# A change to a kernel

A Trainium2 kernel in Tile. Each change is traced through the code before it is run; then its result is given, and at the end why.

## The inputs

From the reference program:

~~~python
D_MODEL = 1024
BATCH = 1
SEQ = 1024
DEPTH = 1
EPS = 1e-6
CONV_WIDTH = 4
N_BRANCHES = 3
GMLP_WIDTH = D_MODEL
GMLP_GROUPS = 8
GMLP_GROUP_DIM = GMLP_WIDTH // GMLP_GROUPS
GMLP_CHUNK = 128
LRU_WIDTH = D_MODEL
LRU_HEADS = 8
LRU_HEAD_DIM = LRU_WIDTH // LRU_HEADS
LRU_C = 8.0
SSD_WIDTH = D_MODEL
SSD_HEAD_DIM = 64
SSD_HEADS = SSD_WIDTH // SSD_HEAD_DIM
SSD_GROUPS = 4
SSD_HEADS_PER_GROUP = SSD_HEADS // SSD_GROUPS
SSD_STATE = 128
SSD_CHUNK = 128
SSD_CONV_DIM = SSD_WIDTH + 2 * SSD_GROUPS * SSD_STATE
MLP_HIDDEN = 4 * D_MODEL
GMLP_IN = 2 * GMLP_WIDTH
LRU_IN = 2 * LRU_WIDTH
SSD_IN = SSD_WIDTH + SSD_CONV_DIM + SSD_HEADS
GATE_IN = N_BRANCHES * D_MODEL
D_IN = GMLP_IN + LRU_IN + SSD_IN + GATE_IN
SPLIT_POINTS = (GMLP_IN,
                GMLP_IN + LRU_IN,
                GMLP_IN + LRU_IN + SSD_WIDTH,
                GMLP_IN + LRU_IN + SSD_WIDTH + SSD_CONV_DIM,
                GMLP_IN + LRU_IN + SSD_IN)
~~~

The reference program's inputs, by name, type and shape:

~~~text
x: float32 [1, 1024, 1024]
norm_mix_g: float32 [1, 1024]
w_in: float32 [1, 1024, 10256]
b_gate: float32 [1, 3, 1024]
gmlp_ln_g: float32 [1, 1024]
gmlp_ln_b: float32 [1, 1024]
gmlp_w_s: float32 [1, 8, 128, 128]
gmlp_b_s: float32 [1, 8, 128]
lru_conv_w: float32 [1, 4, 1024]
lru_conv_b: float32 [1, 1024]
lru_w_r: float32 [1, 8, 128, 128]
lru_b_r: float32 [1, 1024]
lru_w_i: float32 [1, 8, 128, 128]
lru_b_i: float32 [1, 1024]
lru_lambda: float32 [1, 1024]
ssd_conv_w: float32 [1, 4, 2048]
ssd_conv_b: float32 [1, 2048]
ssd_dt_bias: float32 [1, 16]
ssd_a_log: float32 [1, 16]
ssd_d: float32 [1, 16]
ssd_norm_g: float32 [1, 1024]
w_branch_a: float32 [1, 1024, 1024]
w_branch_b: float32 [1, 1024, 1024]
w_branch_c: float32 [1, 1024, 1024]
w_out: float32 [1, 1024, 1024]
norm_mlp_g: float32 [1, 1024]
w_mlp_up: float32 [1, 1024, 4096]
w_mlp_down: float32 [1, 4096, 1024]
final_norm_g: float32 [1024]
~~~

## The kernel

This version passes the check below.

~~~python
from contextlib import ExitStack
import concourse.bass as bass
import concourse.tile as tile
from concourse import mybir
from concourse._compat import with_exitstack
from concourse.masks import make_identity
F32 = mybir.dt.float32
F32R = mybir.dt.float32r
AF = mybir.ActivationFunctionType
ALU = mybir.AluOpType
P = 128
T = 1024
D = 1024
KD = D // P
NCH = T // P
HF = 512
EPS = 1e-6
GELU_C = 0.044715
GELU_S = 0.7978845608028654
C_U, C_V, C_XB, C_GATE, C_Z, C_XBC, C_DT, C_G = 0, 1024, 2048, 3072, 4096, 5120, 7168, 7184
VBLOCKS = ((678, 346, True), (0, 340, False), (340, 338, False))
AHEAD = 2
@with_exitstack
def trunk_kernel(ctx: ExitStack, tc: tile.TileContext, x, norm_mix_g, w_in, b_gate, gmlp_ln_g, gmlp_ln_b,
                 gmlp_w_s, gmlp_b_s, lru_conv_w, lru_conv_b, lru_w_r, lru_b_r, lru_w_i, lru_b_i, lru_lambda,
                 ssd_conv_w, ssd_conv_b, ssd_dt_bias, ssd_a_log, ssd_d, ssd_norm_g,
                 w_branch_a, w_branch_b, w_branch_c, w_out, norm_mlp_g, w_mlp_up, w_mlp_down,
                 final_norm_g, out):
    nc = tc.nc
    x, w_in, b_gate, out = x[0], w_in[0], b_gate[0], out[0]
    w_out, w_up, w_dn = w_out[0], w_mlp_up[0], w_mlp_down[0]
    base = ctx.enter_context(tc.tile_pool(name="base", bufs=1))
    wp = ctx.enter_context(tc.tile_pool(name="w", bufs=6))
    rawp = ctx.enter_context(tc.tile_pool(name="raw", bufs=2))
    small = ctx.enter_context(tc.tile_pool(name="small", bufs=1))
    mainp = ctx.enter_context(tc.tile_pool(name="mainps", bufs=2, space=bass.MemoryType.PSUM))
    auxp = ctx.enter_context(tc.tile_pool(name="auxps", bufs=4, space=bass.MemoryType.PSUM))
    dram = ctx.enter_context(tc.tile_pool(name="scratch", bufs=1, space=bass.MemoryType.DRAM))
    mixers = ExitStack()
    const = mixers.enter_context(tc.tile_pool(name="const", bufs=1))
    lrup = mixers.enter_context(tc.tile_pool(name="lruw", bufs=1))
    halfp = mixers.enter_context(tc.tile_pool(name="half", bufs=16))
    pools = [mixers.enter_context(tc.tile_pool(name="act", bufs=16))]
    xp = mixers.enter_context(tc.tile_pool(name="xn", bufs=16))
    uid = [0]
    def nm(s):
        uid[0] += 1
        return f"{s}_{uid[0]}"
    def act(shape=(P, T), dt=F32):
        return pools[0].tile(list(shape), dt, tag="act", name=nm("a"))
    def half_(shape=(P, HF), dt=F32):
        return halfp.tile(list(shape), dt, tag="half", name=nm("h"))
    def aux():
        return auxp.tile([P, HF], F32, tag="aux", name=nm("aux"))
    def sm(n, tag, dt=F32, bufs=None):
        return small.tile([P, n], dt, tag=tag, name=nm(tag), bufs=bufs)
    tt = nc.vector.tensor_tensor
    stt = nc.vector.scalar_tensor_tensor
    ts = nc.vector.tensor_scalar
    actv = nc.scalar.activation
    mm = nc.tensor.matmul
    def hsl(h):
        return slice(h * HF, h * HF + HF)
    g_row = act()
    rows = []
    for c in range(4):
        t = act()
        nc.sync.dma_start(out=t, in_=x[c * P:(c + 1) * P, :])
        if c == 0:
            nc.scalar.dma_start(out=g_row, in_=norm_mix_g[0].partition_broadcast(P))
        rows.append(t)
    ident = base.tile([P, P], F32, name="ident")
    make_identity(nc, ident)
    ones = const.tile([P, P], F32, name="ones")
    nc.vector.memset(ones, 1.0)
    tri = const.tile([P, P], F32, name="tri")
    nc.gpsimd.affine_select(out=tri, in_=ones, pattern=[[1, P]], compare_op=ALU.is_ge, fill=0.0,
                            base=0, channel_multiplier=-1)
    neg = const.tile([P, P], F32, name="neg")
    ts(out=neg, in0=tri, scalar1=-1.0, scalar2=3.0e38, op0=ALU.add, op1=ALU.mult)
    eps_t = base.tile([P, 2], F32, name="eps_t")
    nc.vector.memset(eps_t[:, 0:1], EPS)
    nc.vector.memset(eps_t[:, 1:2], 4.0 * EPS)
    def rsqrt_small(dst, v, scale, e_ap, e):
        n = v.shape[-1]
        s = sm(8, "rsq_s", bufs=2)[:, :n]
        actv(s, v, AF.Sqrt, scale=scale, bias=e_ap)
        r = sm(8, "rsq_r", bufs=2)[:, :n]
        nc.vector.reciprocal(out=r, in_=s)
        ve = sm(8, "rsq_v", bufs=2)[:, :n]
        ts(out=ve, in0=v, scalar1=scale, scalar2=e, op0=ALU.mult, op1=ALU.add)
        q = sm(8, "rsq_q", bufs=2)[:, :n]
        tt(out=q, in0=r, in1=r, op=ALU.mult)
        tt(out=q, in0=q, in1=ve, op=ALU.mult)
        ts(out=q, in0=q, scalar1=-0.5, scalar2=1.5, op0=ALU.mult, op1=ALU.add)
        tt(out=dst, in0=r, in1=q, op=ALU.mult)
    def row_rms(row, junk):
        ssum = sm(1, "ssum", bufs=2)
        actv(junk, row, AF.Square, accum_out=ssum)
        rs = sm(1, "rs", bufs=2)
        rsqrt_small(rs, ssum, 1.0 / D, eps_t[:, 0:1], EPS)
        return rs
    def split(dst_hi, dst_lo, src, eng=None):
        actv(dst_hi, src, AF.Copy)
        (eng or nc.vector).tensor_tensor(out=dst_lo, in0=src, in1=dst_hi.bitcast(F32), op=ALU.subtract)
    class Pairs:
        def __init__(self, new):
            self.t, self.new = {}, new
        def tile(self, part, half, kp):
            if (part, half, kp) not in self.t:
                self.t[part, half, kp] = self.new((P, 4, 2, P), F32R)
            return self.t[part, half, kp]
        def rhs(self, part, k, half):
            return self.tile(part, half, k // 2)[:, :, k % 2, :]
        def tok(self, part, k, c):
            return self.tile(part, c // 4, k // 2)[:, c % 4, k % 2, :]
    class Whole:
        def __init__(self, hi, lo):
            self.p = (hi, lo)
        def rhs(self, part, k, half):
            return self.p[part][k][:, hsl(half)]
    def norm_rows(row, g):
        xn = act()
        rs = row_rms(row, xn)
        stt(out=xn, in0=row, scalar=rs, in1=g, op0=ALU.mult, op1=ALU.mult)
        return xn
    def transpose_rows(xn, c, dst):
        for q in range(2):
            ps = aux()
            for i in range(4):
                k = q * 4 + i
                nc.tensor.transpose(out=ps[:, i * P:(i + 1) * P], in_=xn[:, k * P:(k + 1) * P], identity=ident)
            for kp in range(2):
                pv = ps[:, kp * 256:kp * 256 + 256].rearrange("p (k l) -> p k l", k=2)
                h_ = dst.tile(0, c // 4, q * 2 + kp)[:, c % 4]
                actv(h_, pv, AF.Copy)
                tt(out=dst.tile(1, c // 4, q * 2 + kp)[:, c % 4], in0=pv, in1=h_.bitcast(F32), op=ALU.subtract)
    def w_pair(in_w):
        if not in_w:
            return act((P, 2, HF), F32R), act((P, 2, HF), F32R)
        return [wp.tile([P, 2, HF], F32R, tag="w", name=nm("wb")) for _ in range(2)]
    def v_weights(bi):
        c0, n, has_dt = VBLOCKS[bi]
        nt = n + (16 if has_dt else 0)
        out_ = []
        for k2 in range(4):
            raw = rawp.tile([P, 2, HF], F32, tag="raw", name=nm("raw"))
            rsl = slice(k2 * 256, k2 * 256 + 256)
            nc.sync.dma_start(out=raw[:, :, :n], in_=w_in[rsl, C_V + c0:C_V + c0 + n].rearrange("(k p) e -> p k e", p=P))
            if has_dt:
                nc.sync.dma_start(out=raw[:, :, n:nt], in_=w_in[rsl, C_DT:C_DT + 16].rearrange("(k p) e -> p k e", p=P))
            if bi == 1:
                hi, lo = w_pair(k2 < 3)
                split(hi[:, :, :nt], lo[:, :, :nt], raw[:, :, :nt])
                out_ += [(hi[:, k, :nt], lo[:, k, :nt]) for k in range(2)]
            else:
                for k in range(2):
                    hi, lo = half_(dt=F32R), half_(dt=F32R)
                    split(hi[:, :nt], lo[:, :nt], raw[:, k, :nt])
                    out_.append((hi[:, :nt], lo[:, :nt]))
        return out_
    X = Pairs(lambda shape, dt_: xp.tile(list(shape), dt_, tag="xn", name=nm("xn")))
    wv0 = None
    for c in range(NCH):
        xn = norm_rows(rows[c], g_row)
        transpose_rows(xn, c, X)
        if c == 0:
            wv0 = v_weights(0)
        if c < 4:
            t = act()
            nc.sync.dma_start(out=t, in_=x[(c + 4) * P:(c + 5) * P, :])
            rows.append(t)
    def columns(name, parts):
        n = sum(a.shape[0] for a in parts)
        rws = const.tile([n, P], F32, name=name + "_r")
        r = 0
        for a in parts:
            nc.gpsimd.dma_start(out=rws[r:r + a.shape[0], :], in_=a)
            r += a.shape[0]
        ps = aux()
        nc.tensor.transpose(out=ps[:, :n], in_=rws[:n, :], identity=ident[:n, :n])
        cols = const.tile([P, n], F32, name=name)
        nc.vector.tensor_copy(out=cols, in_=ps[:, :n])
        return cols
    def rows_of(a):
        return a.rearrange("(n p) -> n p", p=P)
    def softplus(dst, v):
        n = v.shape[-1]
        buf = half_()
        na, z, z2, p = (buf[:, i * P:i * P + n] for i in range(4))
        stt(out=na, in0=v, scalar=-1.0, in1=v, op0=ALU.mult, op1=ALU.min)
        actv(na, na, AF.Exp)
        ts(out=z, in0=na, scalar1=2.0, scalar2=None, op0=ALU.add)
        nc.vector.reciprocal(out=z, in_=z)
        tt(out=z, in0=na, in1=z, op=ALU.mult)
        tt(out=z2, in0=z, in1=z, op=ALU.mult)
        ts(out=p, in0=z2, scalar1=2.0 / 17, scalar2=2.0 / 15, op0=ALU.mult, op1=ALU.add)
        for m in (13, 11, 9, 7, 5, 3, 1):
            tt(out=p, in0=p, in1=z2, op=ALU.mult)
            ts(out=p, in0=p, scalar1=2.0 / m, scalar2=None, op0=ALU.add)
        tt(out=p, in0=p, in1=z, op=ALU.mult)
        stt(out=dst, in0=v, scalar=0.0, in1=p, op0=ALU.max, op1=ALU.add)
    def gelu2(dst, ps, w):
        sq = act()[:, :w]
        actv(sq, ps, AF.Square)
        stt(out=sq, in0=sq, scalar=1.0 / GELU_C, in1=ps, op0=ALU.add, op1=ALU.mult)
        actv(sq, sq, AF.Tanh, scale=GELU_S * GELU_C)
        stt(out=dst, in0=sq, scalar=1.0, in1=ps, op0=ALU.add, op1=ALU.mult)
    dtb = const.tile([P, 16], F32, name="dtb")
    nc.gpsimd.dma_start(out=dtb, in_=ssd_dt_bias[0].partition_broadcast(P))
    al = const.tile([P, 16], F32, name="al")
    nc.gpsimd.dma_start(out=al, in_=ssd_a_log[0].partition_broadcast(P))
    dtr = const.tile([P, NCH, 16], F32, name="dtr")
    v2 = [act() for _ in range(NCH)]
    def v_block(bi, wk):
        c0, n, has_dt = VBLOCKS[bi]
        nt = n + (16 if has_dt else 0)
        for c in range(NCH):
            ps = aux()
            i = 0
            for k in range(KD):
                for a, w in ((0, 0), (0, 1), (1, 0)):
                    mm(ps[:, :nt], X.tok(a, k, c), wk[k][w], start=(i == 0), stop=(i == 3 * KD - 1))
                    i += 1
            gelu2(v2[c][:, c0:c0 + n], ps[:, :n], n)
            if has_dt:
                tt(out=dtr[:, c, :], in0=ps[:, n:nt], in1=dtb, op=ALU.add)
    wv1 = v_weights(1)
    v_block(0, wv0)
    va = columns("va", [b_gate.rearrange("k (n p) -> (k n) p", p=P), rows_of(gmlp_ln_g[0]), rows_of(gmlp_ln_b[0]),
                        rows_of(lru_conv_b[0]), rows_of(lru_b_r[0]), rows_of(lru_b_i[0]), rows_of(lru_lambda[0]),
                        rows_of(ssd_norm_g[0]), rows_of(ssd_conv_b[0]),
                        lru_conv_w[0].rearrange("k (n p) -> (k n) p", p=P)])
    BG, LNG, LNB, LCB, LBR, LBI, LAM, SNG, SCB, LCW = 0, 24, 32, 40, 48, 56, 64, 72, 80, 96
    vb = columns("vb", [ssd_conv_w[0].rearrange("k (n p) -> (k n) p", p=P)])
    vh = const.tile([P, P], F32, name="vh")
    ts(out=vh, in0=va, scalar1=0.5, scalar2=None, op0=ALU.mult)
    scw = const.tile([P, 64], F32, name="scw")
    ts(out=scw, in0=vb, scalar1=0.5, scalar2=None, op0=ALU.mult)
    dt = const.tile([P, NCH, 16], F32, name="dt")
    softplus(dt.rearrange("p c h -> p (c h)"), dtr.rearrange("p c h -> p (c h)"))
    na = const.tile([P, 16], F32, name="na")
    actv(na, al, AF.Exp)
    nlam = const.tile([P, 8], F32, name="nlam")
    ts(out=nlam, in0=va[:, LAM:LAM + 8], scalar1=-1.0, scalar2=None, op0=ALU.mult)
    spl = const.tile([P, 8], F32, name="spl")
    softplus(spl, nlam)
    s1 = const.tile([P, 8], F32, name="s1")
    ts(out=s1, in0=spl, scalar1=-2.0, scalar2=None, op0=ALU.mult)
    s2 = const.tile([P, 8], F32, name="s2")
    ts(out=s2, in0=spl, scalar1=-4.0, scalar2=None, op0=ALU.mult)
    wv2 = v_weights(2)
    v_block(1, wv1)
    adt = const.tile([P, NCH, 16], F32, name="adt")
    ts(out=adt, in0=dt, scalar1=-1.0, scalar2=None, op0=ALU.mult)
    tt(out=adt, in0=adt, in1=na.unsqueeze(1).to_broadcast([P, NCH, 16]), op=ALU.mult)
    adt_f = adt.rearrange("p c h -> p (c h)")
    ps_a = aux()
    mm(ps_a[:, :P], tri, adt_f, start=True, stop=True)
    mm(ps_a[:, P:2 * P], ones, adt_f, start=True, stop=True)
    acs = const.tile([P, P], F32, name="acs")
    nc.vector.tensor_copy(out=acs, in_=ps_a[:, :P])
    nacs = const.tile([P, P], F32, name="nacs")
    ts(out=nacs, in0=acs, scalar1=-1.0, scalar2=None, op0=ALU.mult)
    etot = const.tile([P, P], F32, name="etot")
    actv(etot, ps_a[:, P:2 * P], AF.Exp)
    w2 = const.tile([P, NCH, 16], F32, name="w2")
    w2f = w2.rearrange("p c h -> p (c h)")
    tt(out=w2f, in0=ps_a[:, P:2 * P], in1=acs, op=ALU.subtract)
    actv(w2f, w2f, AF.Exp)
    tt(out=w2f, in0=w2f, in1=dt.rearrange("p c h -> p (c h)"), op=ALU.mult)
    acs_d = dram.tile([2, P, P], F32, name="acs_d")
    nc.tensor.transpose(out=ps_a[:, 2 * P:3 * P], in_=acs, identity=ident)
    acsT = const.tile([P, 2, P], F32, name="acsT")
    nc.vector.tensor_copy(out=acsT[:, 0, :], in_=ps_a[:, 2 * P:3 * P])
    actv(acsT[:, 1, :], ps_a[:, 2 * P:3 * P], AF.Exp)
    nc.gpsimd.dma_start(out=acs_d.rearrange("t r l -> r t l"), in_=acsT)
    acs_v = acs_d.rearrange("t (c h) l -> t c h l", h=16)
    dcol = const.tile([P, 8], F32, name="dcol")
    dv = ssd_d[0].rearrange("(t h) -> h t", h=2)
    for h in range(2):
        nc.gpsimd.dma_start(out=dcol[64 * h:64 * h + 64, :], in_=dv[h].partition_broadcast(64))
    def wtile(src, n=[0]):
        raw = rawp.tile([P, KD, P], F32, tag="raw", name=nm("raw"))
        nc.sync.dma_start(out=raw, in_=src.rearrange("(k p) e -> p k e", p=P))
        hi = wp.tile([P, KD, P], F32R, tag="w", name=nm("wh"))
        lo = wp.tile([P, KD, P], F32R, tag="w", name=nm("wl"))
        n[0] += 1
        split(hi, lo, raw, nc.gpsimd if n[0] % 3 == 0 else nc.vector)
        return hi, lo
    queue, ready, pending = [], [], []
    def unit(src, a, post):
        queue.append((src, a, post))
    def later(gen):
        pending.append(gen)
    def step():
        for g_ in list(pending):
            try:
                next(g_)
            except StopIteration:
                pending.remove(g_)
    def ahead(n):
        while len(ready) < min(n, len(queue)):
            ready.append(wtile(queue[len(ready)][0]))
    def product(ps, w, a, halves=(0, 1)):
        n = 0
        for k in range(KD):
            for wi, ai in ((0, 0), (0, 1), (1, 0)):
                for h in halves:
                    mm(ps[:, hsl(h)], w[wi][:, k, :], a.rhs(ai, k, h), start=(n == 0), stop=(n == 3 * KD - 1))
                n += 1
    def run():
        while queue:
            ahead(AHEAD + 1)
            src, a, post = queue.pop(0)
            w = ready.pop(0)
            ps = mainp.tile([P, T], F32, tag="ps", name=nm("ps"))
            product(ps, w, a)
            post(ps)
            step()
    def unit_in(col, post):
        unit(w_in[:, col:col + P], X, post)
    def conv(dst, ps, taps, bias):
        actv(dst, ps, AF.Identity, scale=taps[3], bias=bias)
        for j in (1, 2, 3):
            stt(out=dst[:, j:], in0=ps[:, :T - j], scalar=taps[3 - j], in1=dst[:, j:], op0=ALU.mult, op1=ALU.add)
    yd = {b: dram.tile([KD, P, T], F32, name=f"y{b}_d") for b in "abc"}
    gd = [dram.tile([KD, P, T], F32, name=f"g{b}_d") for b in range(3)]
    def ssd_units(g):
        S = {}
        def xbc(key, ct):
            def post(ps):
                c = act()
                conv(c, ps, [scw[:, j * 16 + ct:j * 16 + ct + 1] for j in range(4)], vh[:, SCB + ct:SCB + ct + 1])
                t = act()
                actv(t, c, AF.Tanh)
                stt(out=c, in0=t, scalar=1.0, in1=c, op0=ALU.add, op1=ALU.mult)
                S[key] = c
                if key == "x1":
                    later(ssd_stages(g, S))
            unit_in(C_XBC + ct * P, post)
        def z(j):
            def post(ps):
                t = act()
                actv(t, ps, AF.Tanh, scale=0.5)
                stt(out=t, in0=t, scalar=1.0, in1=ps, op0=ALU.add, op1=ALU.mult)
                S["z", j] = t
            unit_in(C_Z + (2 * g + j) * P, post)
        xbc("b", 8 + g)
        xbc("c", 12 + g)
        xbc("x0", 2 * g)
        xbc("x1", 2 * g + 1)
        z(0)
        z(1)
    def ssd_stages(g, S):
        Bf, Cf, Xf = S["b"], S["c"], (S["x0"], S["x1"])
        hs = slice(4 * g, 4 * g + 4)
        Bt = act((P, NCH, P))
        xdt, xw, E, cb, pv, er, sq = {}, {}, {}, {}, {}, {}, {}
        def tok(c):
            return slice(c * P, (c + 1) * P)
        def rows_in(half):
            for q in (2 * half, 2 * half + 1):
                e = E[q] = act((P, 2, 4, P))
                for cc in range(2):
                    nc.gpsimd.dma_start(out=e[:, cc], in_=acs_v[0, 2 * q + cc, hs, :].partition_broadcast(P))
        def s1_(half):
            for q in (2 * half, 2 * half + 1):
                ps = aux()
                for cc in range(2):
                    for j in range(2):
                        o = cc * 256 + j * P
                        nc.tensor.transpose(out=ps[:, o:o + P], in_=Xf[j][:, tok(2 * q + cc)], identity=ident)
                ev = ps.rearrange("p (c h d) -> p c h d", c=2, h=4)
                xdt[q], xw[q] = half_((P, 2, 4, 64)), half_((P, 2, 4, 64))
                tt(out=xdt[q], in0=ev, in1=dt[:, 2 * q:2 * q + 2, hs].unsqueeze(3).to_broadcast([P, 2, 4, 64]), op=ALU.mult)
                tt(out=xw[q], in0=ev, in1=w2[:, 2 * q:2 * q + 2, hs].unsqueeze(3).to_broadcast([P, 2, 4, 64]), op=ALU.mult)
            ps = aux()
            for i in range(4):
                nc.tensor.transpose(out=ps[:, tok(i)], in_=Bf[:, tok(half * 4 + i)], identity=ident)
            actv(Bt[:, half * 4:half * 4 + 4, :], ps.rearrange("p (c n) -> p c n", c=4), AF.Copy)
            cb[half] = aux()
            for i in range(4):
                c = half * 4 + i
                mm(cb[half][:, tok(i)], Bf[:, tok(c)], Cf[:, tok(c)], start=True, stop=True)
            for q in (2 * half, 2 * half + 1):
                e = E[q]
                for cc in range(2):
                    for h in range(4):
                        col = (2 * q + cc) * 16 + 4 * g + h
                        stt(out=e[:, cc, h, :], in0=e[:, cc, h, :], scalar=nacs[:, col:col + 1], in1=neg, op0=ALU.add, op1=ALU.min)
                actv(e, e, AF.Exp)
                for cc in range(2):
                    i = (2 * q + cc) % 4
                    tt(out=e[:, cc], in0=e[:, cc], in1=cb[half][:, tok(i)].unsqueeze(1).to_broadcast([P, 4, P]), op=ALU.mult)
        def s2_(half):
            for j in range(2):
                t = er[half, j] = half_((P, 4, P))
                for h in range(2):
                    nc.gpsimd.dma_start(out=t[64 * h:64 * h + 64], in_=acs_v[1, half * 4:half * 4 + 4, 4 * g + 2 * j + h, :].partition_broadcast(64))
            for q in (2 * half, 2 * half + 1):
                if q == 0:
                    pv[0] = half_((P, 2, 256))
                    nc.gpsimd.memset(pv[0][:, 0, :], 0.0)
                st = aux()
                for cc in range(2):
                    mm(st[:, cc * 256:cc * 256 + 256], Bt[:, 2 * q + cc, :], xw[q][:, cc].rearrange("p h d -> p (h d)"), start=True, stop=True)
                for cc in range(2):
                    c = 2 * q + cc
                    if c == NCH - 1:
                        continue
                    if cc == 1:
                        pv[q + 1] = half_((P, 2, 256))
                    dst = pv[(c + 1) // 2][:, (c + 1) % 2, :]
                    for h in range(4):
                        col = c * 16 + 4 * g + h
                        o = slice(h * 64, h * 64 + 64)
                        stt(out=dst[:, o], in0=pv[q][:, cc, o], scalar=etot[:, col:col + 1],
                            in1=st[:, cc * 256 + h * 64:cc * 256 + h * 64 + 64], op0=ALU.mult, op1=ALU.add)
        def s3_(half):
            tk = hsl(half)
            for j in range(2):
                yo, yi = aux(), aux()
                for i in range(4):
                    c = half * 4 + i
                    mm(yo[:, tok(i)], pv[c // 2][:, c % 2, j * P:(j + 1) * P], Cf[:, tok(c)], start=True, stop=True)
                for i in range(4):
                    c = half * 4 + i
                    for h in range(2):
                        mm(yi[64 * h:64 * h + 64, tok(i)], xdt[c // 2][:, c % 2, 2 * j + h, :], E[c // 2][:, c % 2, 2 * j + h, :], start=True, stop=True)
                y = er[half, j].rearrange("p c l -> p (c l)")
                Z = S["z", j]
                tt(out=y, in0=yo, in1=y, op=ALU.mult)
                tt(out=y, in0=yi, in1=y, op=ALU.add)
                stt(out=y, in0=Xf[j][:, tk], scalar=dcol[:, 2 * g + j:2 * g + j + 1], in1=y, op0=ALU.mult, op1=ALU.add)
                tt(out=Z[:, tk], in0=y, in1=Z[:, tk], op=ALU.mult)
                sq[half, j] = half_()
                actv(sq[half, j], Z[:, tk], AF.Square)
            nc.gpsimd.tensor_tensor(out=sq[half, 0], in0=sq[half, 0], in1=sq[half, 1], op=ALU.add)
        def s4_(half):
            tk = hsl(half)
            vs = aux()
            mm(vs, ones, sq[half, 0], start=True, stop=True)
            r, q = half_(), half_()
            actv(r, vs, AF.Sqrt, scale=1.0 / 256, bias=eps_t[:, 1:2])
            nc.vector.reciprocal(out=r, in_=r)
            tt(out=q, in0=r, in1=r, op=ALU.mult)
            stt(out=q, in0=vs, scalar=256 * 4.0 * EPS, in1=q, op0=ALU.add, op1=ALU.mult)
            ts(out=q, in0=q, scalar1=-0.5 / 256, scalar2=1.5, op0=ALU.mult, op1=ALU.add)
            tt(out=r, in0=r, in1=q, op=ALU.mult)
            for j in range(2):
                Z = S["z", j]
                stt(out=Z[:, tk], in0=Z[:, tk], scalar=va[:, SNG + 2 * g + j:SNG + 2 * g + j + 1], in1=r, op0=ALU.mult, op1=ALU.mult)
                nc.gpsimd.dma_start(out=yd["c"][2 * g + j][:, tk], in_=Z[:, tk])
        rows_in(0)
        yield
        s1_(0)
        yield
        s2_(0)
        yield
        s3_(0)
        rows_in(1)
        yield
        s1_(1)
        s4_(0)
        yield
        s2_(1)
        yield
        s3_(1)
        yield
        s4_(1)
    def lru_units(h):
        S = {}
        def post_x(ps):
            xb = S["xb"] = act()
            conv(xb, ps, [va[:, LCW + j * 8 + h:LCW + j * 8 + h + 1] for j in range(4)], va[:, LCB + h:LCB + h + 1])
            wraw = lrup.tile([P, 256], F32, tag="lr", name=nm("lr"))
            nc.sync.dma_start(out=wraw[:, :P], in_=lru_w_r[0, h])
            nc.sync.dma_start(out=wraw[:, P:], in_=lru_w_i[0, h])
            S["w"] = [lrup.tile([P, 256], F32R, tag=f"lw{i}", name=nm("lw")) for i in range(2)]
            split(S["w"][0], S["w"][1], wraw)
            S["xs"] = []
            for half in range(2):
                p_ = half_(dt=F32R), half_(dt=F32R)
                split(p_[0], p_[1], xb[:, hsl(half)])
                S["xs"].append(p_)
        def post_g(ps):
            S["g2"] = act()
            gelu2(S["g2"], ps, T)
            later(stages())
        def stages():
            xb, w = S["xb"], S["w"]
            y = act()
            for half in range(2):
                tk = hsl(half)
                tri_ = []
                for q in range(2):
                    ps = aux()
                    for n, (wi, ai) in enumerate(((0, 0), (0, 1), (1, 0))):
                        mm(ps, w[wi][:, q * P:(q + 1) * P], S["xs"][half][ai], start=(n == 0), stop=(n == 2))
                    t = half_()
                    o = (LBR, LBI)[q] + h
                    actv(t, ps, AF.Tanh, scale=0.5, bias=vh[:, o:o + 1])
                    tri_.append(t)
                tr, ti = tri_
                m = half_()
                actv(m, tr, AF.Exp, scale=s2[:, h:h + 1], bias=s2[:, h:h + 1])
                actv(tr, tr, AF.Tanh, scale=s1[:, h:h + 1], bias=s1[:, h:h + 1])
                stt(out=m, in0=m, scalar=1.0, in1=tr, op0=ALU.add, op1=ALU.mult)
                stt(out=tr, in0=m, scalar=2.0, in1=m, op0=ALU.add, op1=ALU.mult)
                nc.gpsimd.tensor_scalar(out=m, in0=m, scalar1=1.0, scalar2=1.0, op0=ALU.mult, op1=ALU.add)
                actv(tr, tr, AF.Sqrt, scale=-1.0 / 16)
                stt(out=ti, in0=ti, scalar=1.0, in1=xb[:, tk], op0=ALU.add, op1=ALU.mult)
                nc.gpsimd.tensor_tensor(out=ti, in0=ti, in1=tr, op=ALU.mult)
                nc.vector.tensor_tensor_scan(out=y[:, tk], data0=m, data1=ti, initial=(0.0 if half == 0 else y[:, HF - 1:HF]),
                                             op0=ALU.mult, op1=ALU.add)
            nc.gpsimd.tensor_tensor(out=S["g2"], in0=y, in1=S["g2"], op=ALU.mult)
            nc.gpsimd.dma_start(out=yd["b"][h], in_=S["g2"])
            yield
        unit_in(C_XB + h * P, post_x)
        unit_in(C_GATE + h * P, post_g)
    def gmlp_setup():
        bs = act((P, 8, P))
        nc.gpsimd.dma_start(out=bs, in_=gmlp_b_s[0].partition_broadcast(P))
        nc.gpsimd.tensor_scalar(out=bs, in0=bs, scalar1=0.5, scalar2=0.0, op0=ALU.mult, op1=ALU.add)
        wT = act((P, 8, P))
        wr = act((P, 8, P))
        nc.gpsimd.dma_start(out=wr, in_=gmlp_w_s[0].rearrange("g t s -> t g s"))
        nc.gpsimd.affine_select(out=wr, in_=wr, pattern=[[0, 8], [-1, P]], compare_op=ALU.is_ge, fill=0.0,
                                base=0, channel_multiplier=1)
        for q in range(2):
            ps = aux()
            for i in range(4):
                nc.tensor.transpose(out=ps[:, i * P:(i + 1) * P], in_=wr[:, q * 4 + i, :], identity=ident)
            actv(wT[:, q * 4:q * 4 + 4, :], ps.rearrange("p (c n) -> p c n", c=4), AF.Copy)
        for q in range(2):
            ps = aux()
            mm(ps, ones, wT[:, q * 4:q * 4 + 4, :].rearrange("p c n -> p (c n)"), start=True, stop=True)
            for i in range(4):
                g = q * 4 + i
                stt(out=bs[:, g, :], in0=ps[:, i * P:(i + 1) * P], scalar=vh[:, LNB + g:LNB + g + 1], in1=bs[:, g, :], op0=ALU.mult, op1=ALU.add)
        return wT, bs
    G = []
    def gmlp_unit(g):
        def stages(u2):
            vg = act((P, NCH, P))
            nc.gpsimd.dma_start(out=vg, in_=vn_d[:, g * P:(g + 1) * P].rearrange("(c p) d -> p c d", p=P))
            yield
            if not G:
                G.extend(gmlp_setup())
            wT, bs = G
            y = act()
            for half in range(2):
                ps = aux()
                for i in range(4):
                    mm(ps[:, i * P:(i + 1) * P], vg[:, half * 4 + i, :], wT[:, g, :], start=True, stop=True)
                stt(out=y[:, hsl(half)].rearrange("p (c t) -> p c t", t=P), in0=ps.rearrange("p (c t) -> p c t", t=P),
                    scalar=vh[:, LNG + g:LNG + g + 1], in1=bs[:, g, :].unsqueeze(1).to_broadcast([P, 4, P]), op0=ALU.mult, op1=ALU.add)
            nc.gpsimd.tensor_tensor(out=y, in0=y, in1=u2, op=ALU.mult)
            nc.gpsimd.dma_start(out=yd["a"][g], in_=y)
        def post(ps):
            u2 = act()
            gelu2(u2, ps, T)
            later(stages(u2))
        unit_in(C_U + g * P, post)
    def gate_unit(br, e):
        def post(ps):
            t = act()
            actv(t, ps, AF.Tanh, scale=0.5, bias=vh[:, BG + br * 8 + e:BG + br * 8 + e + 1])
            nc.gpsimd.dma_start(out=gd[br][e], in_=t)
        unit_in(C_G + br * D + e * P, post)
    gates = [(br, e) for br in (2, 1, 0) for e in range(8)]
    for r in range(4):
        ssd_units(r)
        for i in range(2):
            gate_unit(*gates.pop(0))
        lru_units(2 * r)
        gate_unit(*gates.pop(0))
        lru_units(2 * r + 1)
        for i in range(2):
            gate_unit(*gates.pop(0))
        if r == 3:
            for g in range(8):
                gmlp_unit(g)
    while gates:
        gate_unit(*gates.pop(0))
    ahead(AHEAD)
    v_block(2, wv2)
    vn_d = dram.tile([T, D], F32, name="vn_d")
    for c in range(NCH):
        st = sm(12, "bst")
        for i in range(2):
            nc.vector.bn_stats(out=st[:, 6 * i:6 * i + 6], in_=v2[c][:, hsl(i)])
        mv = sm(2, "bmv")
        nc.vector.bn_aggr(out=mv, in_=st.rearrange("p (a b) -> p a b", b=6))
        rs = sm(1, "lrs")
        rsqrt_small(rs, mv[:, 1:2], 1.0, eps_t[:, 1:2], 4.0 * EPS)
        ts(out=v2[c], in0=v2[c], scalar1=mv[:, 0:1], scalar2=rs, op0=ALU.subtract, op1=ALU.mult)
        nc.gpsimd.dma_start(out=vn_d[c * P:(c + 1) * P, :], in_=v2[c])
    run()
    mixers.close()
    pools[0] = ctx.enter_context(tc.tile_pool(name="act2", bufs=43, reuse_waits="tile"))
    def load_y(b, k):
        raw = rawp.tile([P, T], F32, tag="raw", name=nm("raw"))
        nc.sync.dma_start(out=raw, in_=yd[b][k])
        h_, l_ = act(dt=F32R), act(dt=F32R)
        split(h_, l_, raw)
        return h_, l_
    md = {b: dram.tile([KD, P, T], F32, name=f"m{b}_d") for b in "cb"}
    Y = {b: Whole([], []) for b in "cba"}
    M = Pairs(act)
    def load_next(b, k):
        h_, l_ = load_y(b, k)
        Y[b].p[0].append(h_)
        Y[b].p[1].append(l_)
    def branch_unit(b, br, w, e, before, nxt):
        def post(ps):
            t = act()
            nc.scalar.dma_start(out=t, in_=gd[br][e])
            if before:
                mc = act()
                nc.scalar.dma_start(out=mc, in_=md[before][e])
            stt(out=t, in0=t, scalar=1.0, in1=ps, op0=ALU.add, op1=ALU.mult)
            if before:
                (nc.vector if b == "a" else nc.gpsimd).tensor_tensor(out=t, in0=t, in1=mc, op=ALU.add)
            if b != "a":
                nc.gpsimd.dma_start(out=md[b][e], in_=t)
            else:
                for half in range(2):
                    tv = t[:, hsl(half)].rearrange("p (c l) -> p c l", c=4)
                    h_, l_ = M.rhs(0, e, half), M.rhs(1, e, half)
                    actv(h_, tv, AF.Copy, scale=0.5)
                    stt(out=l_, in0=tv, scalar=0.5, in1=h_.bitcast(F32), op0=ALU.mult, op1=ALU.subtract)
            if nxt:
                load_next(nxt, e)
        unit(w[0][:, e * P:(e + 1) * P], Y[b], post)
    for k in range(KD):
        load_next("c", k)
    for b, br, w, before, nxt in (("c", 2, w_branch_c, None, "b"), ("b", 1, w_branch_b, "c", "a"), ("a", 0, w_branch_a, "b", None)):
        for e in range(KD):
            branch_unit(b, br, w, e, before, nxt)
    run()
    wo = [[], []]
    for nb in range(2):
        for k2 in range(4):
            raw = rawp.tile([P, 2, HF], F32, tag="raw", name=nm("raw"))
            nc.sync.dma_start(out=raw, in_=w_out[k2 * 256:k2 * 256 + 256, hsl(nb)].rearrange("(k p) e -> p k e", p=P))
            hi, lo = w_pair(nb == 0 and k2 < 3)
            split(hi, lo, raw)
            wo[nb] += [(hi[:, k, :], lo[:, k, :]) for k in range(2)]
    g_row2 = act()
    nc.scalar.dma_start(out=g_row2, in_=norm_mlp_g[0].partition_broadcast(P))
    H = []
    N = Pairs(act)
    def out_products(ps, nb, c, ks):
        for k in ks:
            for a, w in ((0, 0), (0, 1), (1, 0)):
                mm(ps, M.tok(a, k, c), wo[nb][k][w], start=(k == 0 and a + w == 0), stop=(k == KD - 1 and a == 1))
    for cp in range(NCH // 2):
        pss = [aux(), aux()]
        for i in range(2):
            h = act()
            nc.scalar.dma_start(out=h, in_=x[(2 * cp + i) * P:(2 * cp + i + 1) * P, :])
            H.append(h)
        for ks in (range(KD - 1), (KD - 1,)):
            for i in range(2):
                out_products(pss[i], 0, 2 * cp + i, ks)
        for i in range(2):
            h = H[2 * cp + i]
            tt(out=h[:, hsl(0)], in0=pss[i], in1=h[:, hsl(0)], op=ALU.add)
    done = None
    for c in range(NCH):
        ps = aux()
        out_products(ps, 1, c, range(KD))
        tt(out=H[c][:, hsl(1)], in0=ps, in1=H[c][:, hsl(1)], op=ALU.add)
        xn = norm_rows(H[c], g_row2)
        if done is not None:
            transpose_rows(done, c - 1, N)
        done = xn
    NF = w_up.shape[1] // 256
    up = {}
    def up_post(f):
        def post(ps):
            parts = []
            for half in range(2):
                r = act()[:, :HF]
                actv(r, ps[:, hsl(half)], AF.Relu)
                actv(r, r, AF.Square)
                t = act((P, 2, HF), F32R)
                split(t[:, 0], t[:, 1], r)
                parts.append((t[:, 0], t[:, 1]))
            up[f] = parts
        return post
    for f in range(2 * NF):
        unit(w_up[:, f * P:(f + 1) * P], N, up_post(f))
    def down_weights(fb):
        res = []
        for f in range(2):
            raw = rawp.tile([P, T], F32, tag="raw", name=nm("raw"))
            nc.sync.dma_start(out=raw, in_=w_dn[(fb * 2 + f) * P:(fb * 2 + f + 1) * P, :])
            hi, lo = act(dt=F32R), act(dt=F32R)
            split(hi, lo, raw)
            res.append((hi, lo))
        return res
    fg = None
    def down(fb, wd, last):
        for c in range(NCH):
            for nb in range(2):
                ps = aux()
                i = 0
                for f in range(2):
                    for a, w in ((0, 0), (0, 1), (1, 0)):
                        mm(ps, up[2 * fb + f][c // 4][a][:, (c % 4) * P:(c % 4 + 1) * P], wd[f][w][:, hsl(nb)], start=(i == 0), stop=(i == 5))
                        i += 1
                tt(out=H[c][:, hsl(nb)], in0=ps, in1=H[c][:, hsl(nb)], op=ALU.add)
            if last:
                o = act()
                rs = row_rms(H[c], o)
                stt(out=o, in0=H[c], scalar=rs, in1=fg, op0=ALU.mult, op1=ALU.mult)
                nc.sync.dma_start(out=out[c * P:(c + 1) * P, :], in_=o)
    def next_units(n, split_halves=False):
        ahead(n + 1)
        us = [(queue.pop(0), ready.pop(0)) for _ in range(n)]
        pss = [mainp.tile([P, T], F32, tag="ps", name=nm("ps")) for _ in range(n)]
        if split_halves:
            for half in range(2):
                for (u, w), ps in zip(us, pss):
                    product(ps, w, u[1], (half,))
                if half == 0:
                    transpose_rows(done, NCH - 1, N)
            for (u, w), ps in zip(us, pss):
                u[2](ps)
        else:
            for (u, w), ps in zip(us, pss):
                product(ps, w, u[1])
                u[2](ps)
    next_units(2, True)
    for fb in range(NF):
        wd = down_weights(fb)
        if fb == NF - 1:
            fg = act()
            nc.scalar.dma_start(out=fg, in_=final_norm_g.partition_broadcast(P))
        else:
            next_units(2)
        down(fb, wd, fb == NF - 1)
_INS = ['x', 'norm_mix_g', 'w_in', 'b_gate', 'gmlp_ln_g', 'gmlp_ln_b', 'gmlp_w_s', 'gmlp_b_s', 'lru_conv_w',
        'lru_conv_b', 'lru_w_r', 'lru_b_r', 'lru_w_i', 'lru_b_i', 'lru_lambda', 'ssd_conv_w', 'ssd_conv_b',
        'ssd_dt_bias', 'ssd_a_log', 'ssd_d', 'ssd_norm_g', 'w_branch_a', 'w_branch_b', 'w_branch_c', 'w_out',
        'norm_mlp_g', 'w_mlp_up', 'w_mlp_down', 'final_norm_g']
_OUTS = [((1, 1024, 1024), 'float32')]
def kernel(**inputs):
    import numpy as _np
    import concourse.bacc as _bacc
    import concourse.tile as _tile
    from concourse import mybir as _mybir
    from concourse.bass_utils import run_bass_kernel_spmd as _run
    nc = _bacc.Bacc("TRN2", target_bir_lowering=False, num_devices=1)
    arrays, args = {}, []
    for name in _INS:
        a = _np.ascontiguousarray(inputs[name])
        arrays[f"in_{name}_dram"] = a
        args.append(nc.dram_tensor(f"in_{name}_dram", a.shape, _mybir.dt.from_np(a.dtype), kind="ExternalInput").ap())
    for i, (shape, dtype) in enumerate(_OUTS):
        dt = _mybir.dt.from_np(_np.dtype(dtype))
        args.append(nc.dram_tensor(f"out_{i}_dram", shape, dt, kind="ExternalOutput").ap())
    with _tile.TileContext(nc) as tc:
        trunk_kernel(tc, *args)
    r = _run(nc, [arrays], core_ids=[0])
    return r.results[0]["out_0_dram"]
~~~

## The check

Each version is built for the chip and then run in the instruction-level simulator with its race detector on. The run must end, and the outputs must be finite and agree with the reference within bounds. A version can fail by a data race, a semaphore race, a deadlock, NaN or inf, wrong values, a read of memory that it has not written, or a refusal by the build. The simulator fills memory that was never written with NaN and refuses most reads of bytes that still belong to an earlier tile. Tile gives a tile its slot at its first write; tiles of one tag take their slots in the order in which the code first writes them, while other ready work may be reordered; a deadlock over slots is found when the kernel is built. The race detector takes semaphore waits and drains, with what follows from them, as order. Queue order serves between TensorE's matmuls and transposes, except in the row-tile case below; on another engine it does not order a compute instruction's write after an earlier compute instruction's read, whatever the distance. It also counts as data races, when nothing orders them, two engines on one PSUM bank and 32-partition quadrant, reads included; two matmuls from different row tiles of one tiling mode into one bank and quadrant; and two Pool instructions in which different Q7 cores both read or both write the same 16 partitions, the cores being counted from each operand's start partition. A wait on an engine's compute instruction covers its earlier compute instructions. Most reads of SBUF or PSUM bytes last written under another tensor's name are refused, padding included.

## Change 1, to the kernel above

~~~diff
--- before.py
+++ after.py
@@ -6,6 +6,7 @@
 from concourse.masks import make_identity
 F32 = mybir.dt.float32
 F32R = mybir.dt.float32r
+I32 = mybir.dt.int32
 AF = mybir.ActivationFunctionType
 ALU = mybir.AluOpType
 P = 128
@@ -36,12 +37,13 @@
     mainp = ctx.enter_context(tc.tile_pool(name="mainps", bufs=2, space=bass.MemoryType.PSUM))
     auxp = ctx.enter_context(tc.tile_pool(name="auxps", bufs=4, space=bass.MemoryType.PSUM))
     dram = ctx.enter_context(tc.tile_pool(name="scratch", bufs=1, space=bass.MemoryType.DRAM))
+    normed = ExitStack()
+    xp = normed.enter_context(tc.tile_pool(name="xn", bufs=16, side="right"))
     mixers = ExitStack()
-    const = mixers.enter_context(tc.tile_pool(name="const", bufs=1))
-    lrup = mixers.enter_context(tc.tile_pool(name="lruw", bufs=1))
     halfp = mixers.enter_context(tc.tile_pool(name="half", bufs=16))
     pools = [mixers.enter_context(tc.tile_pool(name="act", bufs=16))]
-    xp = mixers.enter_context(tc.tile_pool(name="xn", bufs=16))
+    lrup = mixers.enter_context(tc.tile_pool(name="lruw", bufs=1))
+    const = mixers.enter_context(tc.tile_pool(name="const", bufs=1))
     uid = [0]
     def nm(s):
         uid[0] += 1
@@ -78,37 +80,32 @@
                             base=0, channel_multiplier=-1)
     neg = const.tile([P, P], F32, name="neg")
     ts(out=neg, in0=tri, scalar1=-1.0, scalar2=3.0e38, op0=ALU.add, op1=ALU.mult)
-    eps_t = base.tile([P, 2], F32, name="eps_t")
-    nc.vector.memset(eps_t[:, 0:1], EPS)
-    nc.vector.memset(eps_t[:, 1:2], 4.0 * EPS)
-    def rsqrt_small(dst, v, scale, e_ap, e):
-        n = v.shape[-1]
-        s = sm(8, "rsq_s", bufs=2)[:, :n]
-        actv(s, v, AF.Sqrt, scale=scale, bias=e_ap)
-        r = sm(8, "rsq_r", bufs=2)[:, :n]
-        nc.vector.reciprocal(out=r, in_=s)
-        ve = sm(8, "rsq_v", bufs=2)[:, :n]
+    eps4 = base.tile([P, 1], F32, name="eps4")
+    nc.vector.memset(eps4, 4.0 * EPS)
+    def rsqrt_col(dst, v, scale, e):
+        ve, r, q = sm(1, "rsq_v", bufs=2), sm(1, "rsq_r", bufs=2), sm(1, "rsq_q", bufs=2)
         ts(out=ve, in0=v, scalar1=scale, scalar2=e, op0=ALU.mult, op1=ALU.add)
-        q = sm(8, "rsq_q", bufs=2)[:, :n]
-        tt(out=q, in0=r, in1=r, op=ALU.mult)
-        tt(out=q, in0=q, in1=ve, op=ALU.mult)
-        ts(out=q, in0=q, scalar1=-0.5, scalar2=1.5, op0=ALU.mult, op1=ALU.add)
-        tt(out=dst, in0=r, in1=q, op=ALU.mult)
+        ts(out=r.bitcast(I32), in0=ve.bitcast(I32), scalar1=1, scalar2=None, op0=ALU.arith_shift_right)
+        ts(out=r.bitcast(I32), in0=r.bitcast(I32), scalar1=-1.0, scalar2=float(0x5F3759DF), op0=ALU.mult, op1=ALU.add)
+        for i in range(3):
+            stt(out=q, in0=r, scalar=ve, in1=r, op0=ALU.mult, op1=ALU.mult)
+            ts(out=q, in0=q, scalar1=-0.5, scalar2=1.5, op0=ALU.mult, op1=ALU.add)
+            tt(out=(dst if i == 2 else r), in0=r, in1=q, op=ALU.mult)
     def row_rms(row, junk):
         ssum = sm(1, "ssum", bufs=2)
         actv(junk, row, AF.Square, accum_out=ssum)
         rs = sm(1, "rs", bufs=2)
-        rsqrt_small(rs, ssum, 1.0 / D, eps_t[:, 0:1], EPS)
+        rsqrt_col(rs, ssum, 1.0 / D, EPS)
         return rs
     def split(dst_hi, dst_lo, src, eng=None):
         actv(dst_hi, src, AF.Copy)
         (eng or nc.vector).tensor_tensor(out=dst_lo, in0=src, in1=dst_hi.bitcast(F32), op=ALU.subtract)
     class Pairs:
-        def __init__(self, new):
+        def __init__(self, *new):
             self.t, self.new = {}, new
         def tile(self, part, half, kp):
             if (part, half, kp) not in self.t:
-                self.t[part, half, kp] = self.new((P, 4, 2, P), F32R)
+                self.t[part, half, kp] = self.new[half % len(self.new)]((P, 4, 2, P), F32R)
             return self.t[part, half, kp]
         def rhs(self, part, k, half):
             return self.tile(part, half, k // 2)[:, :, k % 2, :]
@@ -160,16 +157,6 @@
                     out_.append((hi[:, :nt], lo[:, :nt]))
         return out_
     X = Pairs(lambda shape, dt_: xp.tile(list(shape), dt_, tag="xn", name=nm("xn")))
-    wv0 = None
-    for c in range(NCH):
-        xn = norm_rows(rows[c], g_row)
-        transpose_rows(xn, c, X)
-        if c == 0:
-            wv0 = v_weights(0)
-        if c < 4:
-            t = act()
-            nc.sync.dma_start(out=t, in_=x[(c + 4) * P:(c + 5) * P, :])
-            rows.append(t)
     def columns(name, parts):
         n = sum(a.shape[0] for a in parts)
         rws = const.tile([n, P], F32, name=name + "_r")
@@ -212,28 +199,41 @@
     nc.gpsimd.dma_start(out=al, in_=ssd_a_log[0].partition_broadcast(P))
     dtr = const.tile([P, NCH, 16], F32, name="dtr")
     v2 = [act() for _ in range(NCH)]
-    def v_block(bi, wk):
+    def v_chunk(bi, wk, c):
         c0, n, has_dt = VBLOCKS[bi]
         nt = n + (16 if has_dt else 0)
+        ps = aux()
+        i = 0
+        for k in range(KD):
+            for a, w in ((0, 0), (0, 1), (1, 0)):
+                mm(ps[:, :nt], X.tok(a, k, c), wk[k][w], start=(i == 0), stop=(i == 3 * KD - 1))
+                i += 1
+        gelu2(v2[c][:, c0:c0 + n], ps[:, :n], n)
+        if has_dt:
+            tt(out=dtr[:, c, :], in0=ps[:, n:nt], in1=dtb, op=ALU.add)
+    def v_block(bi, wk):
         for c in range(NCH):
-            ps = aux()
-            i = 0
-            for k in range(KD):
-                for a, w in ((0, 0), (0, 1), (1, 0)):
-                    mm(ps[:, :nt], X.tok(a, k, c), wk[k][w], start=(i == 0), stop=(i == 3 * KD - 1))
-                    i += 1
-            gelu2(v2[c][:, c0:c0 + n], ps[:, :n], n)
-            if has_dt:
-                tt(out=dtr[:, c, :], in0=ps[:, n:nt], in1=dtb, op=ALU.add)
+            v_chunk(bi, wk, c)
+    for c in range(NCH + 1):
+        if c < NCH:
+            xn = norm_rows(rows[c], g_row)
+            if c == 0:
+                wv0 = v_weights(0)
+            if c < 4:
+                t = act()
+                nc.sync.dma_start(out=t, in_=x[(c + 4) * P:(c + 5) * P, :])
+                rows.append(t)
+            transpose_rows(xn, c, X)
+        if c:
+            v_chunk(0, wv0, c - 1)
     wv1 = v_weights(1)
-    v_block(0, wv0)
     va = columns("va", [b_gate.rearrange("k (n p) -> (k n) p", p=P), rows_of(gmlp_ln_g[0]), rows_of(gmlp_ln_b[0]),
                         rows_of(lru_conv_b[0]), rows_of(lru_b_r[0]), rows_of(lru_b_i[0]), rows_of(lru_lambda[0]),
                         rows_of(ssd_norm_g[0]), rows_of(ssd_conv_b[0]),
                         lru_conv_w[0].rearrange("k (n p) -> (k n) p", p=P)])
     BG, LNG, LNB, LCB, LBR, LBI, LAM, SNG, SCB, LCW = 0, 24, 32, 40, 48, 56, 64, 72, 80, 96
     vb = columns("vb", [ssd_conv_w[0].rearrange("k (n p) -> (k n) p", p=P)])
-    vh = const.tile([P, P], F32, name="vh")
+    vh = base.tile([P, P], F32, name="vh")
     ts(out=vh, in0=va, scalar1=0.5, scalar2=None, op0=ALU.mult)
     scw = const.tile([P, 64], F32, name="scw")
     ts(out=scw, in0=vb, scalar1=0.5, scalar2=None, op0=ALU.mult)
@@ -442,7 +442,7 @@
             vs = aux()
             mm(vs, ones, sq[half, 0], start=True, stop=True)
             r, q = half_(), half_()
-            actv(r, vs, AF.Sqrt, scale=1.0 / 256, bias=eps_t[:, 1:2])
+            actv(r, vs, AF.Sqrt, scale=1.0 / 256, bias=eps4)
             nc.vector.reciprocal(out=r, in_=r)
             tt(out=q, in0=r, in1=r, op=ALU.mult)
             stt(out=q, in0=vs, scalar=256 * 4.0 * EPS, in1=q, op0=ALU.add, op1=ALU.mult)
@@ -582,8 +582,6 @@
         if r == 3:
             for g in range(8):
                 gmlp_unit(g)
-    while gates:
-        gate_unit(*gates.pop(0))
     ahead(AHEAD)
     v_block(2, wv2)
     vn_d = dram.tile([T, D], F32, name="vn_d")
@@ -594,21 +592,28 @@
         mv = sm(2, "bmv")
         nc.vector.bn_aggr(out=mv, in_=st.rearrange("p (a b) -> p a b", b=6))
         rs = sm(1, "lrs")
-        rsqrt_small(rs, mv[:, 1:2], 1.0, eps_t[:, 1:2], 4.0 * EPS)
+        rsqrt_col(rs, mv[:, 1:2], 1.0, 4.0 * EPS)
         ts(out=v2[c], in0=v2[c], scalar1=mv[:, 0:1], scalar2=rs, op0=ALU.subtract, op1=ALU.mult)
         nc.gpsimd.dma_start(out=vn_d[c * P:(c + 1) * P, :], in_=v2[c])
     run()
+    while gates:
+        gate_unit(*gates.pop(0))
+    ahead(AHEAD)
     mixers.close()
-    pools[0] = ctx.enter_context(tc.tile_pool(name="act2", bufs=43, reuse_waits="tile"))
+    pools[0] = ctx.enter_context(tc.tile_pool(name="act2", bufs=27, reuse_waits="tile"))
+    late = []
+    def act3(shape=(P, T), dt=F32):
+        return late[0].tile(list(shape), dt, tag="act3", name=nm("b"))
     def load_y(b, k):
         raw = rawp.tile([P, T], F32, tag="raw", name=nm("raw"))
         nc.sync.dma_start(out=raw, in_=yd[b][k])
-        h_, l_ = act(dt=F32R), act(dt=F32R)
+        new = act3 if b == "b" else act
+        h_, l_ = new(dt=F32R), new(dt=F32R)
         split(h_, l_, raw)
         return h_, l_
     md = {b: dram.tile([KD, P, T], F32, name=f"m{b}_d") for b in "cb"}
     Y = {b: Whole([], []) for b in "cba"}
-    M = Pairs(act)
+    M = Pairs(act3)
     def load_next(b, k):
         h_, l_ = load_y(b, k)
         Y[b].p[0].append(h_)
@@ -636,6 +641,9 @@
         unit(w[0][:, e * P:(e + 1) * P], Y[b], post)
     for k in range(KD):
         load_next("c", k)
+    run()
+    normed.close()
+    late.append(ctx.enter_context(tc.tile_pool(name="act3", bufs=16, side="right", reuse_waits="tile")))
     for b, br, w, before, nxt in (("c", 2, w_branch_c, None, "b"), ("b", 1, w_branch_b, "c", "a"), ("a", 0, w_branch_a, "b", None)):
         for e in range(KD):
             branch_unit(b, br, w, e, before, nxt)
@@ -651,7 +659,7 @@
     g_row2 = act()
     nc.scalar.dma_start(out=g_row2, in_=norm_mlp_g[0].partition_broadcast(P))
     H = []
-    N = Pairs(act)
+    N = Pairs(act, act3)
     def out_products(ps, nb, c, ks):
         for k in ks:
             for a, w in ((0, 0), (0, 1), (1, 0)):
@@ -686,7 +694,7 @@
                 r = act()[:, :HF]
                 actv(r, ps[:, hsl(half)], AF.Relu)
                 actv(r, r, AF.Square)
-                t = act((P, 2, HF), F32R)
+                t = act3((P, 2, HF), F32R)
                 split(t[:, 0], t[:, 1], r)
                 parts.append((t[:, 0], t[:, 1]))
             up[f] = parts
@@ -704,6 +712,7 @@
         return res
     fg = None
     def down(fb, wd, last):
+        sums = {}
         for c in range(NCH):
             for nb in range(2):
                 ps = aux()
@@ -713,11 +722,19 @@
                         mm(ps, up[2 * fb + f][c // 4][a][:, (c % 4) * P:(c % 4 + 1) * P], wd[f][w][:, hsl(nb)], start=(i == 0), stop=(i == 5))
                         i += 1
                 tt(out=H[c][:, hsl(nb)], in0=ps, in1=H[c][:, hsl(nb)], op=ALU.add)
+                if last:
+                    o = act()[:, :HF]
+                    ss = sm(1, f"fs{nb}", bufs=2)
+                    actv(o, H[c][:, hsl(nb)], AF.Square, accum_out=ss)
+                    sums[nb] = ss
             if last:
-                o = act()
-                rs = row_rms(H[c], o)
-                stt(out=o, in0=H[c], scalar=rs, in1=fg, op0=ALU.mult, op1=ALU.mult)
-                nc.sync.dma_start(out=out[c * P:(c + 1) * P, :], in_=o)
+                tt(out=sums[0], in0=sums[0], in1=sums[1], op=ALU.add)
+                rs = sm(1, "rs", bufs=2)
+                rsqrt_col(rs, sums[0], 1.0 / D, EPS)
+                for nb in range(2):
+                    o = act()[:, :HF]
+                    stt(out=o, in0=H[c][:, hsl(nb)], scalar=rs, in1=fg[:, hsl(nb)], op0=ALU.mult, op1=ALU.mult)
+                    (nc.sync, nc.scalar)[nb].dma_start(out=out[c * P:(c + 1) * P, hsl(nb)], in_=o)
     def next_units(n, split_halves=False):
         ahead(n + 1)
         us = [(queue.pop(0), ready.pop(0)) for _ in range(n)]
~~~

### Trace

1. The hunks in order.
 - `I32` is added.
 - Pools: `xn` goes into a new stack `normed` on the right side. `half` and `act` are opened before `lruw` and `const`.
 - `rsqrt_small` becomes `rsqrt_col`, on VectorE only, with [P,1] tiles of tag "rsq_*". `eps_t` becomes `eps4`.
 - `Pairs` takes several allocators, chosen by `half % len`.
 - The first loop moves down and interleaves `v_chunk(0, wv0, c - 1)`.
 - `vh` moves to `base`.
 - The left-over gates are queued after the first `run()`, with `ahead(AHEAD)` before `mixers.close()`.
 - `act2` drops from 43 to 27 slots. `act3`, 16 slots on the right, opens after a new `run()` and `normed.close()`.
 - `Y["b"]`, `M`, N's half 1 and the `up` tiles go to `act3`.
 - The last `down` sums squares by halves (tags "fs0", "fs1") and stores by halves on two queues.

2. Is the integer seed in `rsqrt_col` legal and accurate? `ve` is written first; `r.bitcast(I32)` receives `ve >> 1`, then `-1*r + 0x5F3759DF`. The Trainium skill says that VectorE converts integers to fp32, exact only below 2^24, and that raw-bit mode is exact for shifts. So the shift is exact and the second line rounds the seed by some tens of integer units. That is a relative error near 1e-5 on a seed already a few percent off. Three Newton steps take 3.4e-2 to about 1.8e-3, 5e-6, then fp32 level. All operands are one tile under one name, in SBUF. This closes.

3. Do the 16 `act` slots hold in the moved first loop? First writes run `g_row`, rows 0-3, `xn0`, row 4, `xn1`, row 5, then `sq` and `v2[0]` from chunk 0. In a middle trip, c = 3: `g_row` 1, rows 3-7 at most 5, `xn` up to 2, `v2` 3, `sq` 1, which is 12. In the last, c = 8: 8 `v2` and one `sq`. Each row is freed by the `stt` of `norm_rows`. `wv0` takes the 16 `half` slots, and the next `half` write, in `softplus`, comes after the last chunk. `dtb` and `dtr` stand before the loop. This closes.

4. Is there space? `act2` + `xn` is 27*4 + 64 = 172 KiB, and `act2` + `act3` is 43*4 = 172 KiB, the old figure. `vh` adds 512 bytes to `base` for the whole kernel. w and raw take 32 KiB, so 204 KiB = 208896 bytes. `ident`, `vh` and `eps4` add 512 + 512 + 32 padded, giving 209952. `small` holds about twenty padded columns, under 1 KiB, giving at most 210976 of about 212,800. This fits.

5. Do 27 and 16 slots suffice afterwards? Branch c: 16 `Y["c"]` tiles plus `t`; `Y["b"]` fills the 16 `act3` slots. Branch b: `Y["a"]` takes 16 in `act2` after the c tiles are freed. Branch a: the 16 `M` tiles replace `Y["b"]`.
 In the second out-projection loop, `wo[1]` 8, `g_row2` 1, `H` 8, N half 0 8, two `xn`: 27 exactly. `xn2` waits for `xn0`, which `transpose_rows(done, 0, N)` has consumed at c = 1. N's half 1 is first written for chunk 4, when M's half 0 has been read by c = 3. `up` uses the 8 remaining `act3` slots, four per f block. This closes.

6. Which state survives the first `run()`? Gates: 24 in all, five popped in each of four rounds, so 4 left. In round 3 the last units queued are `gmlp_unit(0)` to `gmlp_unit(7)`. Before the change, the four gates followed them in the same `run()`.
 `run` does `post(ps)` then `step()`, and `step` calls `next` on each pending generator once. For g = 6: its post calls `later(stages(u2))`, the same iteration's `step` issues the `vg` DMA and stops at `yield`; unit 7's `step` finishes it.
 For g = 7: post, then `step` reaches the `yield`. The queue is then empty and `while queue` ends. The second half of `stages` for g = 7 stays in `pending`.

7. Do the ssd or lru generators also remain? `ssd_stages(3)` has eight yields and is started at x1. After it come z 2, gates 2, lru 2, gate 1, lru 2, gates 2 and gmlp 8, so it ends. The lru generators need one or two steps. Only g = 7 is left.

8. When does it resume? `mixers.close()` comes next, which ends `act`, the pool that holds `vg`, `u2`, `wT` and `bs`. Then `act2` is opened over `half` (32 KiB) and `act` (64 KiB): its slots 8 to 23 lie on the old `act` slots. `load_next("c", k)` for eight k writes 16 `act2` tiles. Only then does the new `run()` execute gate unit 20, whose post writes `t` from `act2`, and `step()` resumes the generator.
 It runs `mm(..., vg[:, half * 4 + i, :], wT[:, g, :], ...)`, `stt(... in1=bs[:, g, :] ...)` and `nc.gpsimd.tensor_tensor(out=y, in0=y, in1=u2, op=ALU.mult)`. Those four tiles belong to the closed pool, and `y = act()` now comes from `act2`.

9. Was the late use provided for? `vh` went to `base`, which serves the gates' bias and this generator's `vh[:, LNG + g]`. `vg`, `u2`, `wT` and `bs` were not moved.

10. What follows depends on when the closed pool's tiles are released. Releases depend on all accessors of a tile. The accessors of `u2` include the multiply that writes `y`. `y` is the 18th tile of tag "act" in `act2`, after 16 c tiles and one gate tile, in first-write order. If the earlier `act2` tiles must wait for the slots of `wT`, `bs`, `vg` or `u2`, those releases wait for `y`'s chain, and `y` waits for the earlier tiles: a cycle, found at build.
 If instead the close ends the tiles at once, the c loads overwrite them and the read meets another tile's bytes. If `reuse_waits="tile"` lets the scheduler skip the four held slots, 23 remain against 18 needed and the multiply goes through. The printed lines do not decide among these.

11. The rest, briefly. The last `down`: `sums[nb]` is written by `accum_out` before the `tt`, each `o` has its own tile, and the two stores touch disjoint columns. `eps4` is [P,1] and written by a memset. The gates' `X` lives until `normed.close()`, which follows the extra `run()`. These close.

12. Weighing: one fault stands, the g = 7 generator that outlives `mixers.close()`. Its certain part is the use of four tiles after their pool is closed, with an output from the pool that replaces it. The forecast is a slot cycle at build, with a refused stale read as the next likely form; a pass remains possible if tile-wise reuse steps around the held slots.

Verdict before the run: it deadlocks (chance of passing: 17 in 100).

### Result

The version deadlocked.

~~~text
DeadlockException: Deadlock detected!
Tile raw_1019_7486 (needed by I-7487, InstDMACopy from kernel.py::609) is waiting for a slot of tag 'raw' of pool 'raw' (bufs=2); all of that tag's slots are held by raw_1013_7474, raw_1016_7480.
If the tiles on a line above must be live at the same time, raise bufs= for their tag or give some of them another tag.
  line 783, in kernel: with _tile.TileContext(nc) as tc:
~~~

## Trying a fix

Steps 6, 8 and 10 found this. Names raw_1013, raw_1016 and raw_1019 differ by three, the raw and two split tiles of one `load_y`: the c loads, likely waiting for slots under unit 7's tiles. The pending half must be traced before `mixers.close()`; one `step()` does it.

~~~diff
--- before.py
+++ after.py
@@ -597,4 +597,5 @@
         nc.gpsimd.dma_start(out=vn_d[c * P:(c + 1) * P, :], in_=v2[c])
     run()
+    step()
     while gates:
         gate_unit(*gates.pop(0))
~~~

The extra `step()` traces the rest of unit 7's generator while `act` is open, so its `y` comes from `act` and no tile of the closed pool has a later user. The 4 gates still run after the close. Then `act2` needs 17 slots of 27 in the c loads, and 27 of 27 in the second output loop. That exact count and the untested integer seed are the remaining risks. Chance of passing: 82 in 100.

The patched version passed the check.

The pass confirms that finishing unit 7's generator before `mixers.close()` removes the deadlock (not run on a chip). It cures the fault. In the code, no gate product now stands between unit 7's `vg` load and the matmuls that read it. The 17th `act2` tile is the first gate's `t`, not one of the c loads. No other printed place leaves a generator behind.

## Why change 1 failed

The rule comes from the code and the stated slot order: a release waits for all the tile's accessors, and tiles of one tag are first written in code order. An accessor whose output comes later in the replacing pool therefore cannot precede the tiles that wait for that release. In the passing kernel the four left-over gates followed the gmlp units in one `run()`, and its steps finished the generator.

On a chip. The build stops while the instructions are being ordered, so no program exists and nothing reaches a chip.

The trace in hindsight. The forecast was right, with the real cause. Steps 6 to 8 found it, and step 10's first branch fits the deadlock reported.

Step 7 is false: "`ssd_stages(3)` has eight yields". It has seven; 19 units follow x1 in round 3, so it still ends. Step 10 is too broad where it makes the releases of `wT` and `vg` wait for `y`: their last readers are matmuls into PSUM, and only `bs` and `u2` are read by instructions that write `y`. Two smaller slips change nothing: in step 2 the operands `ve`, `r` and `q` are three tiles, not one, and in step 3 row 0 is written before `g_row`.

Step 10 left three outcomes open. The result settles for a cycle at build, against a stale read and against stepping around the held slots; the blocked `raw` tiles were not foreseen as the visible form. That choice rested on a guess about the builder. The deadlock alone did not test steps 2 and 5. The patched version keeps the integer seed, the pool sizes and the slot counts unchanged, and it passed with them.

To carry over. When units are moved out of a queue whose loop also advances pending generators, check that enough steps remain to finish every generator before the pool holding its tiles is closed and its space reused.
